# A change to a kernel

A Trainium2 kernel in raw Bass. Each change is traced through the code before it is run; then its result is given, and at the end why.

## The inputs

From the reference program:

~~~python
D_MODEL = 1024
BATCH = 1
SEQ = 256
DEPTH = 2
N_MIXERS = 4
D_FF = 2816
EPS = 1e-6
S5_GROUP = 16
S5_GROUPS = D_MODEL // S5_GROUP
S5_STATE = 64
DT_MIN = 1e-3
DT_MAX = 1e-1
CONV_W = 31
GM_CHUNK = 128
GM_E = 2 * D_MODEL
GM_HEADS = 8
HEAD_DIM = 64
AT_HEADS = D_MODEL // HEAD_DIM
PATTERNS = ((128, 1), (512, 4), (2048, 16))
N_PATTERNS = len(PATTERNS)
BLOCK = 128
NUM_BUCKETS = 32
MAX_DISTANCE = 2048
N_A_LAYERS = DEPTH // 2
N_B_LAYERS = DEPTH - N_A_LAYERS
ALPHA = (2.0 * DEPTH) ** 0.25
BETA = (8.0 * DEPTH) ** -0.25
LN_EPS = 1e-5
NEG_INF = -1e30
RET_HEADS = 4
RET_QK_DIM = D_MODEL // RET_HEADS
RET_V_DIM = 2 * D_MODEL // RET_HEADS
RET_CHUNK = 128
RET_IN = 2 * RET_HEADS * RET_QK_DIM + 2 * RET_HEADS * RET_V_DIM
NSA_HEADS = 16
NSA_GROUPS = 4
NSA_REP = NSA_HEADS // NSA_GROUPS
NSA_HEAD_DIM = D_MODEL // NSA_HEADS
N_BRANCH = 3
CMP_STRIDE = 16
CMP_LEN = 2 * CMP_STRIDE
CMP_HIDDEN = 256
SLC_BLOCK = 64
SLC_TOPK = 16
WINDOW = 512
Q_BLOCK = 128
PEER_HEADS = 8
def setup_inputs(seed=0):
    out = dict(first_inputs(seed))
    for name, value in second_inputs(seed + 1).items():
        if name != "x":
            out[name + "_2"] = value
    return out
def setup_inputs(seed=0):
    import zlib
    import numpy as np
    out = dict(_drawn_inputs(seed))
    spreads = {}
    factors = {'s5_a_re': 200.0,
     's5_b_glu': 8.0,
     'cv_b_in': 6.198,
     'cv_dw_b': 3.854,
     'cv_ln_b': 6.541,
     'cv_b_out': 4.499,
     'ada_b_2': 3.247,
     'kv_ada_b_2': 29.218,
     'cmp_pe_2': 8.0,
     'cmp_b1_2': 64.0,
     's5_a_im': 15.884,
     's5_log_dt': 15.933,
     's5_b_re': 23.762,
     's5_b_im': 24.406,
     's5_c_re': 23.658,
     's5_c_im': 24.693}
    for name, (base, spread) in spreads.items():
        noise = np.random.default_rng([zlib.crc32(name.encode()), seed]).standard_normal(out[name].shape)
        drawn = base * np.exp(spread * noise) if base else spread * noise
        out[name] = jnp.asarray(drawn.astype(out[name].dtype))
    for name, factor in factors.items():
        out[name] = (out[name] * factor).astype(out[name].dtype)
    return out
~~~

## The kernel

This version passes the check below. Parts that the changes do not touch are left out, as marked.

~~~python
# ... lines 1 to 4 stand in the diff
ALU = mybir.AluOpType
ACT = mybir.ActivationFunctionType
AX = mybir.AxisListType
F32 = mybir.dt.float32
F32R = mybir.dt.float32r
U32 = mybir.dt.uint32
I32 = mybir.dt.int32
P = 128
D = 1024
KC = D // P
T = 256
# ... lines 16 to 18 left out
RING = 4
# ... lines 20 to 25 left out
TAPS = 31
RH, RDK, RDV = 4, 256, 512
NG, NR, HD = 4, 4, 64
NH = NG * NR
CS, CL, CHID = 16, 32, 256
NCMP = T // CS - 1
# ... lines 32 to 38 stand in the diff
WARM, WARM_LN = 22, 24
# ... lines 40 to 46 stand in the diff
STEP = 4
NQ = T // STEP
MOD_BUFS = 4
# ... lines 50 to 66 left out
class Ring:
    def __init__(self, k, total):
# ... lines 69 to 71 left out
        self.lo_done = k.nc.alloc_semaphore("lo_done")
        self.used = k.nc.alloc_semaphore("used")
        self.early = k.nc.alloc_semaphore("early")
        self.issued = self.next = self.n_early = self.split_to = 0
    def take(self, n):
        first = self.next
        self.next += n
        return first
# ... lines 80 to 83 left out
    def wait_split(self, pe, n, half, i=0):
        pe.wait_ge(self.lo_done, 2 * n + half + 1 + 2 * RING * i)
    def wait_used(self, eng, n, more=0):
        eng.wait_ge(self.used, 2 * n + 2 + 2 * more)
    def split_hi(self, act, n, i=0, halves=(0, 1)):
        act.wait_ge(self.landed[n % RING], 16 * (n // RING + 1) + 16 * i)
        for half in halves:
            if not known(i) or n >= 2:
                act.wait_ge(self.used, 2 * n + half - HALVES + 1 + 2 * RING * i)
            act.activation(self.part(n, half, 0), self.raw(n, half), ACT.Copy).then_inc(self.hi_done, 1)
    def split_lo(self, v, n, i=0, halves=(0, 1)):
        for half in halves:
            v.wait_ge(self.hi_done, 2 * n + half + 1 + 2 * RING * i)
            v.tensor_tensor(self.part(n, half, 1), self.raw(n, half), self.part(n, half, 0).bitcast(F32),
                            ALU.subtract).then_inc(self.lo_done, 1)
    def lo_parts(self, eng, first, begin, end):
        if begin:
            eng.wait_ge(self.lo_done, 2 * (first + begin))
        def tile(f, j, i):
            self.split_lo(eng, first + begin + j, i)
        rounds(eng, end - begin, RING, tile)
    def stream(self, sp, early=(), late=()):
        for dst, src in early:
            sp.dma_start(dst, src).then_inc(self.early, 16)
            self.n_early += 16
        end = min(self.total, self.next + RING)
# ... lines 110 to 117 left out
        turns = (end - n - (2 * RING if late else 0)) // RING
# ... lines 119 to 123 left out
        for dst, src in late:
# ... lines 125 to 135 left out
def stage(k, names):
# ... lines 137 to 142 left out
        def _(pool):
            pool.drain()
    numbers = sorted(x.num for x in sems.values())
    begin = 0
    for at in range(1, len(numbers) + 1):
# ... lines 148 to 155 left out
        self.eng, self.sem, self.n = eng, sem, 0
# ... lines 157 to 164 left out
def known(v):
    return isinstance(v, int)
def rounds(eng, n, unroll, body):
# ... lines 168 to 174 left out
        first = full * unroll
    else:
        first = unroll
# ... lines 178 to 180 left out
    at = COLS[name]
    return k.cols[:, at + i:at + i + 1] if known(i) else k.cols[:, bass.ds(i + at, 1)]
def bc(ap, shape):
    return ap.broadcast_to(shape)
# ... lines 185 to 187 left out
        def _(sp):
            k.w.stream(sp)
        @block.tensor
        def _(pe):
            for c2 in range(KC // 2):
                for c in (2 * c2, 2 * c2 + 1):
                    for tt in range(TT):
                        at = (c % 2) * T + tt * P
                        last = pe.transpose(k.ps[:, 4 + c2, at:at + P], src[:, tt, c * P:(c + 1) * P], k.ident[:, :])
                last.then_inc(s["turned"], 1)
        two = lambda ap: ap.rearrange("p (c t) -> p c t", c=2)
        @block.scalar
        def _(act):
            for c2 in range(KC // 2):
                act.wait_ge(s["turned"], c2 + 1)
                act.activation(k.hT[:, 0, 2 * c2:2 * c2 + 2, :], two(k.ps[:, 4 + c2, :]), ACT.Copy).then_inc(s["hi"], 1)
        @block.vector
        def _(v):
            for c2 in range(KC // 2):
                v.wait_ge(s["hi"], c2 + 1)
                v.tensor_tensor(k.hT[:, 1, 2 * c2:2 * c2 + 2, :], two(k.ps[:, 4 + c2, :]),
                                k.hT[:, 0, 2 * c2:2 * c2 + 2, :].bitcast(F32), ALU.subtract)
def split_columns(k, src, n=KC):
    with stage(k, "hi") as (s, block):
        dst = [part(k, p, n, src.shape[2]) for p in range(2)]
        @block.sync
        def _(sp):
            k.w.stream(sp)
        @block.scalar
        def _(act):
            for h in range(2):
                c = slice(h * n // 2, (h + 1) * n // 2)
                act.activation(dst[0][:, c], src[:, c], ACT.Copy).then_inc(s["hi"], 1)
        @block.vector
        def _(v):
            for h in range(2):
                c = slice(h * n // 2, (h + 1) * n // 2)
                v.wait_ge(s["hi"], h + 1)
                v.tensor_tensor(dst[1][:, c], src[:, c], dst[0][:, c].bitcast(F32), ALU.subtract)
# ... lines 227 to 230 left out
        last = pe.matmul(out, a(x), b(y), start=start and x + y == 0, stop=stop and x == 1)
# ... lines 232 to 234 left out
        rows = out.rearrange("(a p) n -> p a n", p=P)
# ... lines 236 to 240 left out
        def _(sp):
            sp.dma_start(k.row[:, 0, :], k.dram["rows"][ROWS[ln_g]]).then_inc(s["g_in"], 16)
            sp.dma_start(k.row[:, 1, :], k.dram["rows"][ROWS[ln_b]]).then_inc(s["b_in"], 16)
            for n, (tt, cols) in enumerate(pieces):
                sp.wait_ge(s["finished"], n + 1)
                sp.dma_start(rows[:, tt, cols], k.x[:, tt, cols]).then_inc(s["out_done"], 16)
            sp.wait_ge(s["out_done"], 16 * len(pieces))
        @block.scalar
        def _(act):
            load_root_table(k, act)
            for tt in range(TT):
                act.wait_ge(s["moments"], tt + 1)
                act.activation(root(tt), aggr(tt)[:, 1:2], ACT.Sqrt, bias=k.eps[:, 2:3]).then_inc(s["rooted"], 1)
# ... lines 254 to 304 left out
        bank = (0, 1, 2, 2, 3, 3, 7, 7)
        turned = lambda kc: k.ps[:, bank[kc], (kc % 2) * T:(kc % 2) * T + T]
# ... lines 307 to 392 left out
        at = kc // 2 % 2 * T
# ... lines 394 to 403 left out
        half = lambda ap, h: ap[:, h * HALF:(h + 1) * HALF]
# ... lines 405 to 515 left out
    def __init__(self, k, src, other=None):
        self.k, self.src, self.other, self.more = k, src, other, None
    def enter(self, s, block, first, done):
        k, src, other = self.k, self.src, self.other
        @block.scalar
        def _(act):
            def gelu(kc):
                act.wait_ge(s["e_sum"], kc + 1)
                act.activation(src[:, kc, :], src[:, kc, :], ACT.Gelu_apprx_tanh).then_inc(s["e_func"], 1)
# ... lines 525 to 554 left out
def splitting(k, block, first, n, after=None, act_first=None, entry=None, ahead=0, beside=None):
# ... lines 556 to 596 left out
    half = quarter // 2
# ... lines 598 to 601 left out
        last = products(pe, out, lambda lo: k.w.part(n, half, lo)[:, q * P:(q + 1) * P],
                        lambda lo: k.hT[:, lo, kc, :], start=kc == 0, stop=kc == KC - 1)
# ... lines 604 to 606 left out
def column_product(k, pe, n, out, i=0, columns=None):
    for half in range(2):
# ... lines 609 to 616 left out
def paired_column_product(k, pe, n, out, i=0):
    for half in range(2):
        k.w.wait_split(pe, n, half, i)
        for q in range(KC // 2):
            kc = half * (KC // 2) + q
            hi, lo = (k.w.part(n, half, p)[:, q * P:(q + 1) * P] for p in range(2))
# ... lines 623 to 629 left out
def row_product(k, pe, n, out, lhsT, start, stop, i=0):
    for half in range(2):
        k.w.wait_split(pe, n, half, i)
        for tt in range(TT):
            last = products(pe, out(tt, half), lambda lo: lhsT(lo, tt), lambda lo: k.w.part(n, half, lo), start, stop)
        last.then_inc(k.w.used, 1)
def project_columns(k, n, evacuate, early=(), entry=None, ahead=0, finish=None):
    first = k.w.take(n)
    with stage(k, "stored " + (entry.sems if entry else "")) as (s, block):
# ... lines 639 to 641 left out
        def _(sp):
            k.w.stream(sp, early)
        @block.tensor
        def _(pe):
            def tile(f, j, i):
                if not known(f) or f >= 4:
                    pe.wait_ge(s["stored"], f - 3)
                column_product(k, pe, first + j, k.ps[:, 4 + j % 4, 0:T], i,
                               s["e_lo"] if entry and known(f) and f == 0 else None)
            rounds(pe, n, RING, tile)
# ... lines 652 to 660 left out
        beside = finished if finish else (lambda v, f: entry.rows(v, s, f)) if isinstance(entry, ModEntry) else None
        splitting(k, block, first, n, after, entry=entry, ahead=ahead, beside=beside)
def project_rows(k, groups=1, evacuate=None, start=True, stop=True, ahead=0, late=(), entry=None, beside=None):
    n = KC * groups
    first = k.w.take(n)
    with stage(k, "stored beside " + (entry.sems if entry else "")) as (s, block):
# ... lines 667 to 669 left out
        def _(sp):
            k.w.stream(sp, (), late)
# ... lines 672 to 689 left out
        splitting(k, block, first, n, after if evacuate else None, ahead=ahead, entry=entry,
                  beside=beside and (lambda v, f: beside(v, s["beside"], f)))
# ... lines 692 to 694 left out
        self.k, self.row, self.rows, self.n = k, first_row, rows, KC * rows
# ... lines 696 to 698 left out
        at = MOD_AT + D * (m % MOD_BUFS)
# ... lines 700 to 736 left out
class ModSums:
    def __init__(self, k, parts, kept, bank, norms, s):
        self.k, self.kept, self.bank, self.norms, self.s = k, kept, bank, norms, s
        self.rows = [(p.row + r, p.acc[r]) for p in parts for r in range(p.rows)]
        self.gates = [(n, row) for n, (row, acc) in enumerate(self.rows) if row in GATES]
        self.first = self.rows[0][0]
    def sums(self, pe, begin=0, end=None):
        k, n_rows = self.k, len(self.rows)
        end = n_rows if end is None else end
# ... lines 746 to 751 left out
    def turns(self, pe):
        k = self.k
        pe.wait_ge(self.s["m_out"], 2)
        for kc in range(KC):
            last = pe.transpose(k.ps[:, self.bank, kc * MOD_ROWS:(kc + 1) * MOD_ROWS], self.kept[:, kc * P:(kc + 1) * P],
                                k.ident[0:MOD_ROWS, 0:MOD_ROWS])
        last.then_inc(self.s["m_turned"], 1)
    def scalar(self, act, between=None):
        k = self.k
        for half in range(2):
# ... lines 762 to 765 left out
        for n, row in self.gates:
# ... lines 767 to 773 left out
    def stored(self, sp):
# ... lines 775 to 790 left out
            st.link(pool.tensor_tensor(gain, gain, of_ln("ln_g"), ALU.mult))
HELD_SEMS = "h_stored"
class HeldUps:
# ... lines 794 to 853 stand in the diff
    first = k.w.take(n_tiles)
    steady = first + 2 * ups
    BODY = 4
    done = k.w.split_before(first)
# ... lines 858 to 864 stand in the diff
        def _(sp):
            k.w.stream(sp, early, late)
        def turns(i):
            return i * (BODY * per // RING)
        @block.tensor
        def _(pe):
            def up(f, bank, n, i):
                if not known(f) or f >= 4:
                    pe.wait_ge(s["summed" if paired else "multiplied"], f - 3)
# ... lines 874 to 878 left out
            def down(f, buf, n, i, start=False, stop=False):
                pe.wait_ge(s["gated"], f + 1)
                row_product(k, pe, n, lambda tt, half: k.ps[:, 2 * tt + half, :],
                            lambda lo, tt: k.gatedT[:, buf, lo, tt * P:(tt + 1) * P], start, stop, turns(i))
            def both(g, j, i):
# ... lines 884 to 889 stand in the diff
            for f in (items - 2, items - 1):
                down(f, f % 2, first + n_tiles - items + f, 0, stop=f == items - 1)
        def splits_beside(eng, split, post, work, done):
            at = 0
            def some(n):
                nonlocal at
                for _ in range(n):
                    if at >= done:
                        split(eng, first + at, 0)
                    work(eng, at, s)
# ... lines 900 to 908 stand in the diff
            for n in range(done, 2 * ups):
                split(eng, first + n, 0)
            post(0, 0)
# ... lines 912 to 922 stand in the diff
                close(items - 1, items - 1)
            for n in range(2):
                split(eng, first + n_tiles - 2 + n, 0)
        @block.scalar
        def _(act):
            def item(f, j):
                if known(f) and f == 0:
                    k.w.wait_used(act, first + ups - 1)
                elif known(f) and f == 1:
                    k.w.wait_used(act, first + 2 * ups - 1)
                else:
                    k.w.wait_used(act, steady + ups - 1 - 2 * per, f * per)
                if not known(f) or f >= 2:
                    act.wait_ge(s["gated"], f - 1)
                if paired:
                    act.activation(k.acted[:, j % 2, :], k.ps[:, 4 + j % 4, T:2 * T], ACT.Copy).then_inc(s["low_out"], 1)
                else:
                    act.activation(k.acted[:, j % 2, :], k.ps[:, 4 + j % 4, 0:T], func).then_inc(s["activated"], 1)
            def close(f, j):
                act.wait_ge(s["summed"], f + 1)
                act.activation(k.acted[:, j % 2, :], k.acted[:, j % 2, :], func).then_inc(s["activated"], 1)
# ... lines 944 to 951 left out
        def _(v):
            def add(f, j):
                v.wait_ge(s["low_out"], f + 1)
                v.tensor_tensor(k.acted[:, j % 2, :], k.acted[:, j % 2, :], k.ps[:, 4 + j % 4, 0:T], ALU.add).then_inc(s["summed"], 1)
            def item(f, j):
                v.wait_ge(s["activated"], f + 1)
                v.tensor_tensor(k.acted[:, j % 2, :], k.acted[:, j % 2, :], factor(f, j % 4), ALU.mult).then_inc(s["multiplied"], 1)
            if beside:
                splits_beside(v, k.w.split_lo, item, beside.vector, done)
            else:
                splits(v, k.w.split_lo, add if paired else item, done, item if paired else None)
            if ahead:
                k.w.split_lo(v, first + n_tiles)
        @block.gpsimd
# ... lines 966 to 971 stand in the diff
                                   ALU.subtract).then_inc(s["gated_hi"], 1)
                pool.wait_ge(s["gated_hi"], f + 1)
                pool.tensor_tensor(k.gatedT[:, j % 2, 1, :], k.acted[:, j % 2, :], k.gatedT[:, j % 2, 0, :].bitcast(F32),
                                   ALU.subtract).then_inc(s["gated"], 1)
# ... lines 976 to 978 left out
def ffn(k, i, j, entry, early=(), beside=None, ahead=1):
    gated_mlp(k, FF // P, 2, ACT.Silu, lambda f, b: k.ps[:, 4 + b, T:2 * T], early, beside=beside, entry=entry, ahead=ahead,
              late=row_loads(k, f"post{i}{2 * j}") if ahead else ())
# ... lines 982 to 985 left out
class ScanLayout:
    def __init__(self, k):
        big = k.big
        of_tiles = lambda at: big[:, at:at + 4096].rearrange("p (s m) -> p s m", s=ST)
        self.into = [of_tiles(2048 + 4096 * n) for n in range(2)]
        self.turned = [of_tiles(10240 + 4096 * n) for n in range(2)]
# ... lines 992 to 1000 left out
        acted = k.acted[:, :, :].rearrange("p b t -> p (b t)")
        self.skip = [acted, picks[:, 0:512]]
        self.mult = picks[:, 512:768]
        self.work = [big[:, 0:512], big[:, 512:1024], acted]
        self.z = [big[:, 1024:1536], big[:, 1536:2048]]
class ScanTables:
    sems = "bc_in dt_exp mag_exp red sines zeroed table summed placed"
    def __init__(self, k):
        big = k.big
        self.k, self.par, self.at = k, s5_par(k), ScanLayout(k)
# ... lines 1011 to 1052 left out
        for dst, at, h in self.places[b]:
# ... lines 1054 to 1062 left out
    def work(self, v, s):
        k, par, at = self.k, self.par, self.at
        st = Steps(v, s["table"])
        q = lambda n: par[:, n, :]
        tt = lambda o, a, b, op: st.link(v.tensor_tensor(q(o), q(a), q(b), op))
# ... lines 1068 to 1156 left out
        for n in range(6):
            m = 1 << n
            lo, hi = slice(0, m), slice(m, 2 * m)
# ... lines 1160 to 1186 left out
    at = ScanLayout(k)
    into, turned, outof, inner, chunks = at.into, at.turned, at.outof, at.inner, at.chunks
    cols_of = lambda name, n: k.cols[:, COLS[name]:COLS[name] + n]
    first = k.w.take(KC)
    entry = Entry(k, 1, True, 0.5)
# ... lines 1192 to 1195 left out
        def _(sp):
            k.w.stream(sp)
# ... lines 1198 to 1216 left out
        splitting(k, block, first, KC, after, entry=entry)
# ... lines 1218 to 1221 left out
        def _(act):
            act.wait_ge(s["stored"], KC)
            for n in range(0, 16, 2):
                act.wait_ge(s["g_turned"], n + 1)
                act.activation(*put(n), ACT.Copy).then_inc(s["g_act"], 1)
                act.activation(*moves(KC - 2)[n], ACT.Copy)
        @block.vector
        def _(v):
            v.wait_ge(s["stored"], KC)
            for n in range(1, 16, 2):
                v.wait_ge(s["g_turned"], n + 1)
                v.tensor_copy(*put(n)).then_inc(s["g_dve"], 1)
                v.tensor_copy(*moves(KC - 2)[n])
# ... lines 1235 to 1245 left out
    groups = ST // 4
    with stage(k, "v_ready v_read dve mult_ready zed by_sin s_real s_ready m_ready m_zeroed m_stored y_ready y_read") as (s, block):
        @block.sync
        def _(sp):
            k.w.stream(sp)
# ... lines 1251 to 1391 left out
    project_rows(k, ahead=1, late=row_loads(k, "post01"), entry=SplitEntry(k, yT))
# ... lines 1393 to 1396 left out
def conv(k, mods):
    big = k.big
# ... lines 1399 to 1415 left out
    entry = Entry(k, 4, True, 0.5)
    n_tiles = 2 * KC
    first = k.w.take(n_tiles)
    done = k.w.split_before(first)
    names = "stored zero_v zero_p gated_v gated_p tap_v product tap_p diagonal tap_t chunk_v chunk_p chunk_t mean_in centred squared_ var_in rooted inverse normed "
    with stage(k, names + Entry.sems + " " + MOD_SEMS) as (s, block):
# ... lines 1422 to 1425 left out
        def _(sp):
            k.w.stream(sp)
            mod.stored(sp)
# ... lines 1429 to 1434 left out
            pe.wait_ge(s["stored"], n_tiles)
# ... lines 1436 to 1460 left out
            def store(f):
                c, gate = f // 2, f % 2
                k.w.wait_used(act, first + f)
                act.activation((g if gate else a)[:, c, :], k.ps[:, 4 + f % 4, 0:T], ACT.Sigmoid if gate else ACT.Identity,
                               bias=col(k, "cv_b_in", c + KC * gate)).then_inc(s["stored"], 1)
# ... lines 1466 to 1568 left out
        def _(pool):
# ... lines 1570 to 1577 left out
            for m, c in enumerate(CONV_GPSIMD):
                acc = lambda p, m=m: sums_p[:, 2 * (m % 2) + p, :]
                for i in range(2, TAPS):
# ... lines 1581 to 1584 left out
                    dst = z[:, c, :] if i == TAPS - 1 else acc(i % 2)
# ... lines 1586 to 1591 left out
    project_rows(k, ahead=1, late=row_loads(k, "post11", "cv_b_out"), entry=SplitEntry(k, sq))
def retention(k, mods):
    big = k.big
# ... lines 1595 to 1601 left out
    half = view(22528, 4, T)
    project_columns(k, 16, lambda act, f, ps: act.activation(raw[:, f, :], ps, ACT.Copy),
                    [(dec, k.dram["decay"]), (rope, k.dram["rope"])], entry=ModEntry(k, N_RET, ln=False, coef=0.5))
    def store(act, g, tt, h, ps):
        cols = slice((g % 2) * 1024 + h * 512, (g % 2) * 1024 + h * 512 + 512)
        if g < 2:
            return act.activation(val[:, tt, cols], ps, ACT.Copy)
        return act.activation(gate[:, tt, cols], ps, ACT.Silu)
# ... lines 1610 to 1623 left out
    project_rows(k, 4, store, ahead=1, beside=rotate)
    retention_core(k, mods, qk, val, gate, dec)
def retention_core(k, mods, qk, val, gate, dec):
    big = k.big
# ... lines 1628 to 1631 left out
    first = k.w.take(n_tiles)
# ... lines 1633 to 1639 left out
    bank = lambda h, tt: 4 + 2 * (h % 2) + tt
    columns = lambda h, tt: out[:, tt, 512 * h:512 * h + 512]
    def turned(kc):
        return k.ps[:, bank(kc // 4, kc % 4 // 2), kc % 2 * T:kc % 2 * T + T]
    names = "scored decayed summed moments rooted inverted centred scaled turned hi lo dve " + MOD_SEMS
    with stage(k, names) as (s, block):
        mod = ModSums(k, mods, k.tmp[0:MOD_ROWS, 0, :], 0, (N_PEER1,), s)
        @block.sync
        def _(sp):
            k.w.stream(sp, (), ln_loads(k, 2, "00"))
            mod.stored(sp)
# ... lines 1651 to 1705 left out
        def _(act):
# ... lines 1707 to 1720 left out
            def weights(begin, end):
                for f in range(max(begin, done), end):
                    k.w.split_hi(act, first + f)
# ... lines 1724 to 1739 left out
        def _(pool):
            for f in range(done, 2):
                k.w.split_lo(pool, first + f)
            mod.gpsimd(pool)
            for f in range(2, n_tiles + 1):
                k.w.split_lo(pool, first + f)
        @block.vector
        def _(v):
# ... lines 1748 to 1751 left out
            def moments(h):
# ... lines 1753 to 1763 left out
                for tt in range(TT):
                    v.scalar_tensor_tensor(columns(h, tt), k.ps[:, bank(h, tt), :], aggr(h, tt)[:, 0:1],
                                           gate[:, tt, 512 * h:512 * h + 512], ALU.subtract, ALU.mult).then_inc(s["centred"], 1)
# ... lines 1767 to 1769 left out
            def columns_lo(h):
                for kc in range(4 * h, 4 * h + 4):
                    v.wait_ge(s["hi"], 2 * (kc // 2) + 2)
                    v.tensor_tensor(k.hT[:, 1, kc % KC, :], turned(kc), k.hT[:, 0, kc % KC, :].bitcast(F32),
                                    ALU.subtract).then_inc(s["lo"], 1)
            moments(0)
            moments(1)
            columns_lo(0)
            columns_lo(1)
            moments(2)
# ... lines 1780 to 1785 stand in the diff
    keys = big[:, 4096:6144].rearrange("p (c n) -> p c n", c=16)
    sc_ = big[:, 6144:10240].rearrange("p (t c n) -> p t c n", t=TT, c=16)
    comb = big[:, 10240:10240 + TT * PH * N_PAIRS].rearrange("p (r n) -> p r n", n=N_PAIRS)
# ... lines 1789 to 1803 left out
    W = big.rearrange("p (i t) -> p i t", i=PK)
    one1 = k.tmp[:, 0, :].rearrange("p (g q i) -> p g q i", g=2, q=4)
    one2 = k.tmp[:, 1, :].rearrange("p (g q i) -> p g q i", g=2, q=4)
# ... lines 1807 to 1822 stand in the diff
            for tt in range(TT):
                for g in range(4):
                    if tt:
                        pe.wait_ge(s["stored"], g + 1)
# ... lines 1827 to 1829 left out
                    last.then_inc(s["scored"], 1)
            beside.tensor(pe)
            pe.wait_ge(s["picked"], 1)
            for w in range(3):
# ... lines 1834 to 1839 stand in the diff
                if n == 4:
                    beside.scalar(act, 0, 1)
                act.wait_ge(s["scored"], n + 1)
                act.activation(sc_[:, n // 4, 4 * (n % 4):4 * (n % 4) + 4, :].rearrange("p c n -> p (c n)"),
                               k.ps[:, n % 4, :], ACT.Copy).then_inc(s["stored"], 1)
            beside.scalar(act, 1, HELD_EXP)
            act.wait_ge(s["maxed"], 1)
# ... lines 1847 to 1852 stand in the diff
            def best16(rows, stored=None):
                for n, (r, vo, io) in enumerate(rows):
                    if stored is not None and n % 4 == 0:
                        v.wait_ge(s["stored"], stored + n // 4 + 1)
                    st.done(v.max(vo[:, 0:8], r))
                st.wait()
# ... lines 1859 to 1888 left out
            v.tensor_tensor(cvf, cvf, bc(sm[:, 0:16].unsqueeze(2), [P, TT * PH, PTOP]), ALU.subtract).then_inc(s["maxed"], 1)
# ... lines 1890 to 1908 left out
            select(1, ALU.is_equal, k.iota[:, 0:PTOP], lambda tt: sif[:, tt].rearrange("p (h c) n -> p c h n", c=2)[:, 1])
            st.wait()
            v.wait_ge(s["exped"], 1)
            st.link(v.tensor_reduce(sm[:, 16:32], cvf, AX.X, ALU.add))
# ... lines 1913 to 1949 stand in the diff
                last = eng.tensor_scalar(one2[:, g % 2, q, :], src, pick_at(1, t), pick_at(2, t), ALU.is_equal, ALU.mult)
            return last
        @block.vector
        def _(v):
            def weigh(g):
# ... lines 1955 to 1967 stand in the diff
                t4 = k.pickT[:, 0, STEP * g:STEP * g + STEP]
                v.tensor_tensor(one1[:, g % 2], bc(iota.unsqueeze(1), [P, STEP, P]), bc(t4.unsqueeze(2), [P, STEP, P]),
                                ALU.is_equal).then_inc(s["first"], 1)
                second(v, iota, g, ON_VECTOR).then_inc(s["second_v"], 1)
# ... lines 1972 to 1983 stand in the diff
                second(pool, k.iota[:, :], g, on_gpsimd(g)).then_inc(s["second_p"], 1)
                if g % 4 in (1, 2) and g // 4 + 1 < EXTRA:
                    k.w.split_lo(pool, extra + g // 4 + 1, 0, (g % 4 - 1,))
        @block.tensor
        def _(pe):
            for g in range(groups):
                e = g // 4
                pe.wait_ge(s["second_v"], g + 1)
                pe.wait_ge(s["second_p"], g + 1)
                pe.wait_ge(s["second_a"], with_scalar(g))
                if g >= 4:
                    pe.wait_ge(s["weighted"], g - 3)
                for q in range(STEP):
                    last = pe.matmul(k.ps[:, g % 4, q * P:(q + 1) * P], one2[:, g % 2, q, :], one1[:, g % 2, q, :],
                                     start=True, stop=True)
                last.then_inc(s["scattered"], 1)
# ... lines 2000 to 2017 stand in the diff
                for q in on_scalar(g):
                    act.activation(one2[:, g % 2, q, :], k.iota[:, :], ACT.Abs, bias=negated_at(0, g * STEP + q)).then_inc(s["far"], 1)
                if g >= 2:
                    store(g - 2)
                act.wait_ge(s["far"], with_scalar(g))
                for q in on_scalar(g):
                    t = g * STEP + q
# ... lines 2025 to 2040 stand in the diff
    big = k.big
    kvs = big[:, 0:2048].rearrange("p (c t) -> p c t", c=8)
# ... lines 2043 to 2053 left out
    project_columns(k, 16, keep, entry=ModEntry(k, N_KV, more=(N_NSA, other_columns(k))), ahead=1)
    first = k.w.take(4)
    with stage(k, "blocked") as (s, block):
        @block.sync
        def _(sp):
            k.w.stream(sp)
# ... lines 2060 to 2073 left out
        splitting(k, block, first, 4, after, ahead=1)
        @block.vector
        def _(v):
            for c in range(2):
                for m in range(16):
                    v.tensor_scalar(blk[:, c, m, :].rearrange("p (g n) -> p g n", g=NG),
                                    kvs[:, 4 * c:4 * c + 4, 2 * m:2 * m + CS * (NCMP - 1) + 1:CS],
                                    col(k, "cmp_pe", 16 * c + m), None, ALU.add).then_inc(s["blocked"], 1)
    first = k.w.take(8)
# ... lines 2083 to 2088 left out
        def _(sp):
            sp.dma_start(w2k, k.dram["cmp_w2k"]).then_inc(s["w2_in"], 16)
            sp.dma_start(w2v, k.dram["cmp_w2v"]).then_inc(s["w2_in"], 16)
            k.w.stream(sp)
# ... lines 2093 to 2160 left out
def nsa(k):
    big = k.big
# ... lines 2163 to 2180 left out
    first = k.w.take(1)
    gate = lambda qt: gates[:, qt, :].rearrange("p (h b) -> p b h", b=3)
    items = [(qt, h) for qt in (1, 0) for h in range(NH)]
    n_items = len(items)
    wide = lambda qt: P * (qt + 1)
    rows = lambda h: slice(64 * (h % 2), 64 * (h % 2) + 64)
# ... lines 2187 to 2189 left out
    split = k.w.split_before(first)
# ... lines 2191 to 2194 left out
        def _(sp):
            k.w.stream(sp)
# ... lines 2197 to 2388 left out
    project_rows(k, ahead=1, late=ln_loads(k, 10, "10"), entry=SplitEntry(k, oT))
# ... lines 2390 to 2401 left out
        k.big_t = sb("big", [P, PK * T])
        k.big = k.big_t[:, :]
        k.ident = sb("ident", [P, P])
        k.iota = sb("iota", [P, P])
        k.acted = sb("acted", [P, 2, T])
        k.gatedT = sb("gatedT", [P, 2, 2, T], F32R)
        k.pickT = sb("pickT", [P, 3, T])
# ... lines 2409 to 2415 left out
        k.ps = ctx.enter_context(nc.psum_tensor("ps", [P, 8, 512], F32))
        k.row = k.big[:, 24576:26624].rearrange("p (a n) -> p a n", a=2)
# ... lines 2418 to 2425 left out
            def _(act):
                par = s5_par(k)
                for n in (A_RE, A_IM, DT):
                    act.dma_start(par[:, n, :], dram["s5_par"][n]).then_inc(s["par_in"], 16)
                act.wait_ge(s["in_"], 64)
                act.activation(k.c_act[:, :], k.cols[:, COLS["c"]:COLS["c"] + KC], ACT.Silu)
                act.wait_ge(s["par_in"], 48)
# ... lines 2433 to 2443 left out
            def _(pool):
                pool.memset(ScanLayout(k).turned[1], 0.0)
                pool.memset(ScanLayout(k).outof[0][:, 0:ST // 2, :], 0.0)
            @block.sync
            def _(sp):
                sp.dma_start(k.x[:, :, :], k.dram["x_in"].rearrange("(a p) n -> p a n", p=P)).then_inc(s["in_"], 16)
                sp.dma_start(k.cols[:, :], k.dram["cols_in"]).then_inc(s["in_"], 16)
                sp.dma_start(k.ident[:, :], k.dram["ident_in"]).then_inc(s["in_"], 16)
                sp.dma_start(k.iota[:, :], k.dram["iota_in"]).then_inc(s["in_"], 16)
                k.w.stream(sp)
                sp.wait_ge(s["in_"], 64)
# ... lines 2455 to 2498 left out
    both = column_tiles(a["cv_w_in"][0])
# ... lines 2500 to 2529 left out
    rows = [a["norm_post"].reshape(6, D), a["cv_b_out"].reshape(1, D)]
# ... lines 2531 to 2533 left out
    rows = np.concatenate(rows)
# ... lines 2535 to 2580 left out
~~~

## The check

Each version is built for the chip and then run in the instruction-level simulator with its race detector on. The run must end, and the outputs must be finite and agree with the reference within bounds. A version can fail by a data race, a semaphore race, a deadlock, NaN or inf, wrong values, a read of memory that it has not written, or a refusal by the build. The simulator fills memory that was never written with NaN and refuses most reads of bytes that still belong to an earlier tile. The race detector takes semaphore waits and drains, with what follows from them, as order. Queue order serves between TensorE's matmuls and transposes, except in the row-tile case below; on another engine it does not order a compute instruction's write after an earlier compute instruction's read, whatever the distance. It also counts as data races, when nothing orders them, two engines on one PSUM bank and 32-partition quadrant, reads included; two matmuls from different row tiles of one tiling mode into one bank and quadrant; and two Pool instructions in which different Q7 cores both read or both write the same 16 partitions, the cores being counted from each operand's start partition. A wait on an engine's compute instruction covers its earlier compute instructions. Most reads of SBUF or PSUM bytes last written under another tensor's name are refused, padding included.

## Change 1, to the kernel above

~~~diff
--- before.py
+++ after.py
@@ -1,4 +1,4 @@
-from contextlib import ExitStack, contextmanager
+from contextlib import ExitStack, contextmanager, nullcontext
 import numpy as np
 import concourse.bass as bass
 from concourse import mybir
@@ -32,7 +32,7 @@
 PH, PK, PTOP = 8, 128, 16
 ON_VECTOR, ON_GPSIMD, ON_SCALAR = (0, 1), (2,), (3,)
 HELD = 40
-EXTRA = 16
+EXTRA = 17
 KEPT = HELD + EXTRA
 PAIRS = ((0, 1, 16), (1, 2, 8), (3, 2, 4), (5, 3, 2), (8, 8, 1))
 N_PAIRS = sum(na * nb for _, na, nb in PAIRS)
@@ -40,7 +40,6 @@
 GATES = (2, 5, 10, 13)
 N_RET, N_PEER0, N_KV, N_NSA, N_PEER1 = range(5)
 NORMS = ((1, 0, None), (4, 3, 0), (7, 6, 1), (9, 8, 1), (12, 11, 2))
-HELD_POOL = 36
 HELD_EXP = 28
 STATE, GH = 64, 16
 ST = D // GH * STATE // P
@@ -794,60 +793,68 @@
     def __init__(self, k, n, func, dst, bank, s):
         self.k, self.n, self.func, self.dst, self.bank, self.s = k, n, func, dst, bank, s
         self.first = k.w.take(n)
-    def tensor(self, pe):
+    def tensor(self, pe, last=False):
         def item(f, j, i):
             if not known(f) or f >= 2:
                 pe.wait_ge(self.s["h_stored"], f - 1)
-            column_product(self.k, pe, self.first + j, self.k.ps[:, self.bank + j % 2, 0:T], i)
-        rounds(pe, self.n, RING, item)
+            column_product(self.k, pe, self.first + j, self.k.ps[:, self.bank + (j + 1) % 2, 0:T], i)
+        if not last:
+            rounds(pe, self.n - 1, RING, item)
+        else:
+            item(self.n - 1, (self.n - 1) % RING, (self.n - 1) // RING)
     def store(self, act, f):
         self.k.w.wait_used(act, self.first + f)
-        act.activation(self.dst[:, f, :], self.k.ps[:, self.bank + f % 2, 0:T], self.func).then_inc(self.s["h_stored"], 1)
+        act.activation(self.dst[:, f, :], self.k.ps[:, self.bank + (f + 1) % 2, 0:T], self.func).then_inc(self.s["h_stored"], 1)
     def scalar(self, act, begin, end):
         for f in range(begin, end):
             self.k.w.split_hi(act, self.first + f)
             if f >= 1:
                 self.store(act, f - 1)
-        if end == self.n:
-            self.store(act, self.n - 1)
     def lo_parts(self, eng, begin, end):
         self.k.w.lo_parts(eng, self.first, begin, end)
-def held_downs(k, items, src):
+def held_downs(k, items, src, s, block, lo_in_order, summed, ready, gelus, weights):
     first = k.w.take(items)
-    with stage(k, "gated_hi gated") as (s, block):
-        @block.sync
-        def _(sp):
-            k.w.stream(sp)
-        @block.tensor
-        def _(pe):
-            def item(f, j, i):
-                pe.wait_ge(s["gated"], f + 1)
-                row_product(k, pe, first + j, lambda tt, half: k.ps[:, 2 * tt + half, :],
-                            lambda lo, tt: k.gatedT[:, j % 2, lo, tt * P:(tt + 1) * P], known(f) and f == 0, False, i)
-            rounds(pe, items, RING, item)
-        @block.scalar
-        def _(act):
-            def item(f, j, i):
-                k.w.split_hi(act, first + j, i)
-            rounds(act, items, RING, item)
-        @block.vector
-        def _(v):
-            def item(f, j, i):
-                k.w.split_lo(v, first + j, i)
-            rounds(v, items, RING, item)
-        @block.gpsimd
-        def _(pool):
-            def item(f, j):
-                if f >= 2:
-                    k.w.wait_used(pool, first + f - 2)
-                a = src(f)
-                pool.tensor_tensor(k.gatedT[:, j % 2, 0, :], a, bc(k.iota[:, 0:1], [P, T]), ALU.subtract).then_inc(s["gated_hi"], 1)
-                pool.wait_ge(s["gated_hi"], f + 1)
-                pool.tensor_tensor(k.gatedT[:, j % 2, 1, :], a, k.gatedT[:, j % 2, 0, :].bitcast(F32),
-                                   ALU.subtract).then_inc(s["gated"], 1)
-            for f in range(items):
-                item(f, f % 2)
-def gated_mlp(k, items, ups, func, factor, early=(), start=True, beside=None, entry=None, ahead=0, late=()):
+    @block.sync
+    def _(sp):
+        k.w.stream(sp)
+    @block.tensor
+    def _(pe):
+        def item(f, j, i):
+            if known(f) and f == 0:
+                summed(pe)
+            pe.wait_ge(s["held"], f + 1)
+            row_product(k, pe, first + j, lambda tt, half: k.ps[:, 2 * tt + half, :],
+                        lambda lo, tt: k.gatedT[:, j % 2, lo, tt * P:(tt + 1) * P], known(f) and f == 0, False, i)
+        rounds(pe, items, RING, item)
+    @block.scalar
+    def _(act):
+        def item(f, j, i):
+            if known(f):
+                gelus(act, f)
+            k.w.split_hi(act, first + j, i)
+        rounds(act, items, RING, item)
+    @block.vector
+    def _(v):
+        def item(f, j, i):
+            k.w.split_lo(v, first + j, i)
+            if known(f):
+                weights(v, f)
+        lo_in_order(v)
+        rounds(v, items, RING, item)
+    @block.gpsimd
+    def _(pool):
+        def item(f, j):
+            if f >= 2:
+                k.w.wait_used(pool, first + f - 2)
+            ready(pool, f)
+            a = src(f)
+            pool.tensor_tensor(k.gatedT[:, j % 2, 0, :], a, bc(k.iota[:, 0:1], [P, T]), ALU.subtract).then_inc(s["held_hi"], 1)
+            pool.wait_ge(s["held_hi"], f + 1)
+            pool.tensor_tensor(k.gatedT[:, j % 2, 1, :], a, k.gatedT[:, j % 2, 0, :].bitcast(F32),
+                               ALU.subtract).then_inc(s["held"], 1)
+        for f in range(items):
+            item(f, f % 2)
+def gated_mlp(k, items, ups, func, factor, early=(), start=True, beside=None, entry=None, ahead=0, late=(), within=None, ready=None):
     paired = ups == 1
     per = ups + 1
     n_tiles = per * items
@@ -858,7 +865,7 @@
     done_hi = max(done, 2) if entry else done
     k.w.split_to = first + n_tiles + ahead
     names = ["activated multiplied gated_hi gated" + (" low_out summed" if paired else "")] + [x.sems for x in (beside, entry) if x]
-    with stage(k, " ".join(names)) as (s, block):
+    with (nullcontext(within) if within else stage(k, " ".join(names))) as (s, block):
         if entry:
             entry.enter(s, block, first, done)
         @block.sync
@@ -884,6 +891,8 @@
                 n = steady + j * per
                 up(g + 2, (j + 2) % 4, n, i)
                 down(g, j % 2, n + ups, i, start=start and known(g) and g == 0)
+            if ready:
+                ready(pe)
             up(0, 0, first, 0)
             up(1, 1, first + ups, 0)
             rounds(pe, items - 2, BODY, both)
@@ -900,9 +909,10 @@
                     at += 1
             some(2 * ups)
             post(0, 0)
+            some(1)
             for g in range(items - 2):
                 post(g + 1, (g + 1) % BODY)
-                some(per)
+                some(per - 1 if g == 0 else per)
             post(items - 1, (items - 1) % BODY)
             some(2)
         def splits(eng, split, post, done, close=None):
@@ -912,11 +922,16 @@
             if close:
                 close(0, 0)
             def one(g, j, i):
+                early = known(g) and g == 0
+                if early:
+                    split(eng, steady, 0)
                 post(g + 1, j + 1)
-                for u in range(per):
+                if not early:
+                    split(eng, steady + j * per, turns(i))
+                if close:
+                    close(g + 1, j + 1)
+                for u in range(1, per):
                     split(eng, steady + j * per + u, turns(i))
-                    if close and u == 0:
-                        close(g + 1, j + 1)
             rounds(eng, items - 2, BODY, one)
             post(items - 1, items - 1)
             if close:
@@ -966,6 +981,8 @@
         def _(pool):
             def item(f, j, i):
                 pool.wait_ge(s["multiplied"], f + 1)
+                if known(f) and f == 0 and within:
+                    k.w.wait_used(pool, first - 1)
                 if not known(f) or f >= 2:
                     k.w.wait_used(pool, steady + per - 1 - 2 * per, f * per)
                 pool.tensor_tensor(k.gatedT[:, j % 2, 0, :], k.acted[:, j % 2, :], bc(k.iota[:, 0:1], [P, T]),
@@ -1780,6 +1797,9 @@
             moments(3)
             columns_lo(2)
             columns_lo(3)
+PEER_SEMS = ("scored stored dve maxed exped picked turned picks_in " + HELD_SEMS +
+             " placed first second_v second_p second_a far scattered act_stored weighted extra_done extra_gelu extra_weighted"
+             " held_hi held activated multiplied gated_hi gated low_out summed")
 def peer(k, layer, norm, late, ahead):
     big = k.big
     qT = big[:, 0:4096].rearrange("p (c t) -> p c t", c=16)
@@ -1807,16 +1827,16 @@
     func = ACT.Gelu_apprx_tanh
     project_columns(k, 16, lambda act, f, ps: act.activation(qT[:, f, :], ps, ACT.Copy),
                     [(keys, k.dram["peer_keys"][layer])], entry=ModEntry(k, norm))
-    with stage(k, "scored stored dve maxed exped picked turned " + HELD_SEMS) as (s, block):
+    iota = k.ps[:, 7, 0:P]
+    with stage(k, PEER_SEMS) as (s, block):
         beside = HeldUps(k, HELD, func, W[:, PK - HELD:, :], 6, s)
-        extra = k.w.take(1)
+        extra = k.w.take(EXTRA)
         @block.sync
         def _(sp):
             k.w.stream(sp)
         @block.gpsimd
         def _(pool):
-            beside.lo_parts(pool, 0, HELD_POOL)
-            pool.wait_ge(k.w.lo_done, 2 * (beside.first + HELD))
+            beside.lo_parts(pool, 0, HELD)
             k.w.split_lo(pool, extra)
         @block.tensor
         def _(pe):
@@ -1834,6 +1854,7 @@
                 for tt in range(TT):
                     last = pe.transpose(k.ps[:, w, tt * P:(tt + 1) * P], pick[:, w, tt, :], k.ident[:, :])
             last.then_inc(s["turned"], 1)
+            beside.tensor(pe, True)
         @block.scalar
         def _(act):
             for n in range(8):
@@ -1847,6 +1868,7 @@
             act.activation(cv, cv, ACT.Exp).then_inc(s["exped"], 1)
             beside.scalar(act, HELD_EXP, HELD)
             k.w.split_hi(act, extra)
+            beside.store(act, HELD - 1)
         @block.vector
         def _(v):
             st = Steps(v, s["dve"])
@@ -1913,37 +1935,44 @@
             st.link(v.reciprocal(sm[:, 16:32], sm[:, 16:32]))
             v.tensor_tensor(pick[:, 2].rearrange("p t (h n) -> p (t h) n", h=PH), cvf,
                             bc(sm[:, 16:32].unsqueeze(2), [P, TT * PH, PTOP]), ALU.mult).then_inc(s["picked"], 1)
-            beside.lo_parts(v, HELD_POOL, HELD)
             v.wait_ge(s["turned"], 1)
-            v.tensor_copy(k.pickT[:, :, :], k.ps[:, 0:3, 0:T])
-            v.tensor_scalar(k.acted[:, :, :], k.ps[:, 1:3, 0:T], -1.0, None, ALU.mult)
-    groups = T // 4
-    def pick_at(row, t):
-        return k.pickT[:, row, t:t + 1] if known(t) else k.pickT[:, row, bass.ds(t, 1)]
-    def negated_at(row, t):
-        return k.acted[:, row, t:t + 1] if known(t) else k.acted[:, row, bass.ds(t, 1)]
-    def tokens(g, rows):
-        return W[:, rows, STEP * g:STEP * g + STEP]
-    def whole_from(e):
-        return min(groups, STEP * e + 5)
-    def unheld(g):
-        return PK - HELD - sum(whole_from(e) <= g for e in range(EXTRA))
-    def on_gpsimd(g):
-        return (2, 3) if g % 4 == 0 else (2,)
-    def on_scalar(g):
-        return () if g % 4 == 0 else (3,)
-    def with_scalar(g):
-        return sum(len(on_scalar(n)) for n in range(g + 1))
-    k.w.take(EXTRA - 1)
-    with stage(k, "placed first second_v second_p second_a far scattered act_stored weighted extra_done extra_gelu extra_weighted") as (s, block):
-        iota = k.ps[:, 7, 0:P]
+            v.tensor_copy(k.pickT[:, :, :], k.ps[:, 0:3, 0:T]).then_inc(s["picks_in"], 1)
+            v.wait_ge(s["h_stored"], HELD - 1)
+            v.tensor_copy(iota, k.iota[:, :]).then_inc(s["placed"], 1)
+            v.tensor_scalar(k.acted[:, :, :], k.ps[:, 1:3, 0:T], -1.0, None, ALU.mult).then_inc(s["picks_in"], 1)
+        groups = T // 4
+        def pick_at(row, t):
+            return k.pickT[:, row, t:t + 1] if known(t) else k.pickT[:, row, bass.ds(t, 1)]
+        def negated_at(row, t):
+            return k.acted[:, row, t:t + 1] if known(t) else k.acted[:, row, bass.ds(t, 1)]
+        def tokens(g, rows):
+            return W[:, rows, STEP * g:STEP * g + STEP]
+        def whole_from(e):
+            return min(groups, STEP * e + 5)
+        def unheld(g):
+            return PK - HELD - sum(whole_from(e) <= g for e in range(EXTRA))
+        def on_gpsimd(g):
+            return (2, 3) if g % 4 == 0 else (2,)
+        def on_scalar(g):
+            return () if g % 4 == 0 else (3,)
+        def with_scalar(g):
+            return sum(len(on_scalar(n)) for n in range(g + 1))
         def bank(e):
             return k.ps[:, 4 + e % 3, 0:T]
         def scattered(g):
             return k.ps[:, g % 4, :].rearrange("p (q i) -> p i q", q=STEP)
-        @block.sync
-        def _(sp):
-            k.w.stream(sp)
+        def gelu(act, e):
+            k.w.wait_used(act, extra + e)
+            at = STEP * whole_from(e)
+            last = act.activation(bank(e)[:, 0:at], bank(e)[:, 0:at], func)
+            if at < T:
+                last = act.activation(W[:, PK - HELD - 1 - e, at:], bank(e)[:, at:], func)
+            last.then_inc(s["extra_gelu"], 1)
+        def weigh_extra(v, e):
+            v.wait_ge(s["extra_gelu"], e + 1)
+            v.wait_ge(s["act_stored"], whole_from(e))
+            dst = W[:, PK - HELD - 1 - e, 0:STEP * whole_from(e)]
+            v.tensor_tensor(dst, dst, bank(e)[:, 0:STEP * whole_from(e)], ALU.mult).then_inc(s["extra_weighted"], 1)
         def second(eng, src, g, qs):
             for q in qs:
                 t = g * STEP + q
@@ -1955,13 +1984,8 @@
                 v.wait_ge(s["act_stored"], g + 1)
                 dst = tokens(g, slice(unheld(g), PK))
                 v.tensor_tensor(dst, dst, scattered(g)[:, unheld(g):, :], ALU.mult).then_inc(s["weighted"], 1)
-            def weigh_extra(e):
-                v.wait_ge(s["extra_gelu"], e + 1)
-                v.wait_ge(s["act_stored"], whole_from(e))
-                dst = W[:, PK - HELD - 1 - e, 0:STEP * whole_from(e)]
-                v.tensor_tensor(dst, dst, bank(e)[:, 0:STEP * whole_from(e)], ALU.mult).then_inc(s["extra_weighted"], 1)
-            v.tensor_copy(iota, k.iota[:, :]).then_inc(s["placed"], 1)
             v.wait_ge(s["placed"], 1)
+            v.wait_ge(s["picks_in"], 2)
             for g in range(groups):
                 if g >= 2:
                     v.wait_ge(s["scattered"], g - 1)
@@ -1972,12 +1996,12 @@
                 if g >= 2:
                     weigh(g - 2)
                 if g >= 7 and g % 4 == 3:
-                    weigh_extra((g - 7) // 4)
+                    weigh_extra(v, (g - 7) // 4)
             for g in (groups - 2, groups - 1):
                 weigh(g)
-            weigh_extra(EXTRA - 1)
         @block.gpsimd
         def _(pool):
+            pool.wait_ge(s["picks_in"], 1)
             for g in range(groups):
                 if g >= 2:
                     pool.wait_ge(s["scattered"], g - 1)
@@ -2000,18 +2024,15 @@
                 if g % 4 == 0 and e >= 3:
                     pe.wait_ge(s["extra_weighted"], e - 2)
                 column_quarter(k, pe, extra + e, bank(e), g % 4)
+            pe.wait_ge(s["extra_weighted"], EXTRA - 3)
+            for quarter in range(4):
+                column_quarter(k, pe, extra + EXTRA - 1, bank(EXTRA - 1), quarter)
         @block.scalar
         def _(act):
             def store(g):
                 act.wait_ge(s["scattered"], g + 1)
                 act.activation(tokens(g, slice(0, unheld(g))), scattered(g)[:, 0:unheld(g), :], ACT.Copy).then_inc(s["act_stored"], 1)
-            def gelu(e):
-                k.w.wait_used(act, extra + e)
-                at = STEP * whole_from(e)
-                last = act.activation(bank(e)[:, 0:at], bank(e)[:, 0:at], func)
-                if at < T:
-                    last = act.activation(W[:, PK - HELD - 1 - e, at:], bank(e)[:, at:], func)
-                last.then_inc(s["extra_gelu"], 1)
+            act.wait_ge(s["picks_in"], 2)
             for g in range(groups):
                 if g >= 2:
                     act.wait_ge(s["scattered"], g - 1)
@@ -2025,16 +2046,35 @@
                     act.activation(one2[:, g % 2, q, :], one2[:, g % 2, q, :], ACT.Relu, bias=pick_at(2, t),
                                    scale=negated_at(1, t)).then_inc(s["second_a"], 1)
                 if g >= 6 and g % 4 == 2:
-                    gelu(g // 4 - 1)
+                    gelu(act, g // 4 - 1)
                 if g % 4 in (0, 1) and g // 4 + 1 < EXTRA:
                     k.w.split_hi(act, extra + g // 4 + 1, 0, (g % 4,))
             for g in (groups - 2, groups - 1):
                 store(g)
-            gelu(EXTRA - 1)
-    def weight(f, b):
-        return W[:, f, :] if known(f) else big[:, bass.ds(f * T, T)]
-    held_downs(k, KEPT, lambda f: weight(f + PK - HELD if f < HELD else f - HELD + PK - KEPT, 0))
-    gated_mlp(k, PK - KEPT, 1, func, weight, start=False, ahead=ahead, late=late)
+            gelu(act, EXTRA - 2)
+        def weight(f, b):
+            return W[:, f, :] if known(f) else big[:, bass.ds(f * T, T)]
+        def held_row(f):
+            return weight(f + PK - HELD if f < HELD else f - HELD + PK - KEPT, 0)
+        def last_gelu(act, f):
+            if f == 1:
+                gelu(act, EXTRA - 1)
+        def last_weights(v, f):
+            if f < 2:
+                weigh_extra(v, EXTRA - 2 + f)
+        def lo_in_order(v):
+            v.wait_ge(k.w.lo_done, 2 * (extra + EXTRA))
+        def scatter_read(pe):
+            pe.wait_ge(s["weighted"], groups)
+        def row_ready(pool, f):
+            if f == 0:
+                pool.wait_ge(s["weighted"], groups)
+            if f == HELD:
+                pool.wait_ge(s["extra_weighted"], EXTRA)
+        def extras_read(pe):
+            pe.wait_ge(s["extra_weighted"], EXTRA)
+        held_downs(k, KEPT, held_row, s, block, lo_in_order, scatter_read, row_ready, last_gelu, last_weights)
+        gated_mlp(k, PK - KEPT, 1, func, weight, start=False, ahead=ahead, late=late, within=(s, block), ready=extras_read)
 def other_columns(k):
     return k.big[:, 18432:20480].rearrange("p (c t) -> p c t", c=KC)
 def shared_kv(k):
~~~

### Trace

1. Hunks in order.
- `nullcontext` is imported.
- `EXTRA` goes 16 → 17, so `KEPT` = 57 and `PK - KEPT` = 71.
- `HELD_POOL` is removed.
- `HeldUps`: tile f goes to bank `6 + (f+1) % 2`; tile 39 is issued separately; the last `store` moves out. `held_downs` joins the caller's block with `held`, `held_hi` and five hooks.
- `gated_mlp` gains `within` and `ready`; `splits_beside` and `splits` reorder splits around `post`; Pool gains `wait_used(pool, first - 1)`.
- `PEER_SEMS` merges four stages of `peer`, so three stage ends go.
- `take(EXTRA)` at once; Pool makes all 40 lo parts; TensorE runs tile 39 after the transposes; ScalarE stores 39 after `split_hi(extra)`.
- VectorE adds `picks_in`, moves the `iota` copy into bank 7 behind `h_stored >= 39`; `gelu` and `weigh_extra` are hoisted.
- Group loops wait on `picks_in`; TensorE adds extra 16; `gelu(16)`, `weigh_extra(15)` and `weigh_extra(16)` move into the downs.

2. Held banks. f=0 uses bank 7, f=1 bank 6, f=38 bank 7, f=39 bank 6. The last call is `item(39, 3, 9)`: tile `first+3` at turn 9, bank `6 + 4 % 2` = 6, and `store(39)` reads `6 + 40 % 2` = 6. It waits `h_stored >= 38`, the store of tile 37, the earlier user of bank 6. The `iota` write to bank 7 follows `h_stored >= 39`, the store of tile 38; TensorE's tile 39 is on another bank. `rounds` with 39 items is left out.

3. Split order. `lo_done` is a plain count. Pool now makes lo parts 0..39, then extra 0, then extras 1..16 (`g // 4 + 1 < 17` reaches g = 61, 62), each gated by `hi_done`. The removed Pool wait on `lo_done` served the hand-over from VectorE, which is gone. VectorE starts again only behind `lo_done >= 2 * (extra + EXTRA)`. ScalarE splits extra 16 at g = 60, 61. `split_hi(extra)` needs `used >= 2n + half - HALVES + 1`; `HALVES` is left out. It stands before `store(39)`, and the earlier `split_hi(39)` before `store(38)` has the same shape, so no cycle shows.

4. Scatter into banks 0..3 without the stage end. TensorE at g=0 waits `second_v >= 1` and `second_p >= 1`. VectorE's loop starts behind `placed >= 1` and `picks_in >= 2`, so both reads of `k.ps[:, 0:3]` have completed. ScalarE last read banks 0..3 in its `stored` copies, which VectorE waited for in `best16`. Bank 6 is next written by extra 2 (`4 + 2 % 3`) at g=8, which waits `second_a >= 6`; those ScalarE instructions follow `store(39)`, and a wait covers earlier ones.

5. `W` rows, ScalarE side. Tile 39 goes to `W[:, 127]`. VectorE's `weigh(0)` reads rows 88..127 behind `act_stored >= 1`, incremented after `store(39)` on the same queue. `store(0)` writes rows 0..87, columns 0:4, over `qT`, `keys`, `sc_`, `comb`. It waits `scattered >= 1`, which follows `second_v`, after all of VectorE's selection, and TensorE's score matmuls. That reuse of `big` is closed by `act.wait_ge(s["scattered"], g + 1)`.

6. Extras. `whole_from(14)` = 61, `whole_from(15)` = `whole_from(16)` = 64. In the loops `gelu` runs e=0..14 (g=6..62) and `weigh_extra` e=0..14 (g=7..63). Extra 16 uses bank 5 after `extra_weighted >= 14`, that is e=13, the previous user of bank 5. `gelu(15)` follows the loop and `gelu(16)` comes at f=1 of the downs; with `at` = 256 neither writes `W`. Rows 72 and 71 are filled wholly by `store`, since `unheld(63)` = 88 − 15 = 73. The `extra_gelu` counts stay in order 1..17. The hooks need f=0 and f=1 known; `first = unroll` suggests a peeled first round, the rest is left out. ScalarE does `split_hi(first)`, then `gelu(16)`, which needs only `used` of extra 16. VectorE does `split_lo(first+1)` behind a `hi_done` that follows it. No cycle.

7. Downs. f<40 reads row f+88; f=40..56 reads row f − 40 + 71 = 71..87. Pool waits `weighted >= 64` at f=0 and `extra_weighted >= 17` at f=40. TensorE's `start` matmul into banks 0..3 waits `weighted >= 64`; `weigh(63)` itself followed `act_stored >= 64`, covering ScalarE's reads of those banks. `gatedT` reuse waits `used` of tile f−2. These waits close each access.

8. `gated_mlp` within the block: 71 items, `per` = 2, 142 tiles, `steady = first + 2`. `up(0)` and `up(1)` write banks 4 and 5 after `extra_weighted >= 17`; banks 6 and 7 (the `iota` reads) precede that on VectorE. Pool at f=0 waits `used >= 2*(first-1) + 2`, all downs finished, so `gatedT` slots 0 and 1 are free. The semaphore names used here are unused earlier in the stage. `factor` reads rows 0..70, written by `store`; `activated` follows on ScalarE. ScalarE overwrites `k.acted` behind `wait_used(act, first)`; the earlier reads through `negated_at` were covered by TensorE's `second_a >= 48` wait, and TensorE's later `used` carries that order. `rounds` now gets 69 items with unroll 4; its remainder code is left out.

9. Reordered splits. In `one`, g=0 splits `steady`, posts 1, closes 1, splits `steady+1`; g=1 posts 2, splits `steady+2`, closes 2, splits `steady+3`. Every tile is split once in ascending order, so `hi_done` and `lo_done` counts hold. In `splits_beside`, 1 + (per − 1) = per. `post(1)` waits for up 1, already split; the earlier split of `steady` needs `used` only from earlier tiles. No new cycle.

10. `one1` and `one2` in `k.tmp`, and Pool's entry. Pool waits `picks_in >= 1` only: the `pickT` copy, which follows all selection instructions on VectorE, so any use of `k.tmp` there is covered. In `second` Pool reads `k.iota` and `pickT` only. Both `picks_in` increments come from VectorE; the Trainium skill's PSUM page states that its queue is strict FIFO, so value 1 belongs to the copy. VectorE's own write of `one1` at g=0 follows its waits on `placed` and `picks_in`. The `k.acted` write reads banks 1, 2 while TensorE writes bank 6 and ScalarE reads bank 6: disjoint.

11. Total tiles and the stream. After `project_columns`, `peer` takes 40 + 17 + 57 + 142 = 256, as before (40 + 16 + 56 + 144). The order changes: consumed are 40 ups, 17 ups, 57 downs, then the paired pattern. The host code that orders the weight stream is left out; whether it derives from `HELD`, `EXTRA`, `KEPT` cannot be read, and the diff does not touch it. SP's first `stream` call runs with `next` after 57 tiles, later calls continue in queue order; its slot waits are left out.

12. Resources. The merged stage holds 28 semaphores; the Trainium skill's overview gives 256 per core. SBUF does not grow. Several rolled loops now share one block per engine; register use is not printed.

13. Weighing. No printed access lacks an order and no wait cycle was found. The riskiest new access is the `iota` copy into bank 7 while held products still run, closed by `v.wait_ge(s["h_stored"], HELD - 1)` together with the bank flip that sends tile 39 to bank 6. Remaining risk lies in left-out lines: `rounds` remainders, `stream`, the selection code and the host weight order. The version is expected to pass.

Verdict before the run: it passes the check (chance of passing: 62 in 100).

### Result

The version passed the check. It also gave the right result on a Trainium2 chip.

## Why change 1 passed

A near version failed with a data race:

~~~text
PsumBankConflict: PSUM bank conflict (core 0): PE WRITE(ps) and the earlier DVE WRITE(ps) both use PSUM bank 7, partitions 0-31, and nothing orders them: the earlier instruction is DVE instruction #1614 and engine PE is only synchronized with DVE instructions through #1613.
Prior Instruction I-15969 : DVE TensorCopy out=[dt.float32@ps_set+3840:[[4096, 128], [1, 128]]] in=[dt.float32@iota_set:[[128, 128], [1, 128]]]  update:S[placed_16]++1
[cut]
~~~

From that version to this one:

~~~diff
--- before.py
+++ after.py
@@ -798,5 +798,5 @@
             if not known(f) or f >= 2:
                 pe.wait_ge(self.s["h_stored"], f - 1)
-            column_product(self.k, pe, self.first + j, self.k.ps[:, self.bank + j % 2, 0:T], i)
+            column_product(self.k, pe, self.first + j, self.k.ps[:, self.bank + (j + 1) % 2, 0:T], i)
         if not last:
             rounds(pe, self.n - 1, RING, item)
@@ -805,5 +805,5 @@
     def store(self, act, f):
         self.k.w.wait_used(act, self.first + f)
-        act.activation(self.dst[:, f, :], self.k.ps[:, self.bank + f % 2, 0:T], self.func).then_inc(self.s["h_stored"], 1)
+        act.activation(self.dst[:, f, :], self.k.ps[:, self.bank + (f + 1) % 2, 0:T], self.func).then_inc(self.s["h_stored"], 1)
     def scalar(self, act, begin, end):
         for f in range(begin, end):
@@ -1828,5 +1828,5 @@
     project_columns(k, 16, lambda act, f, ps: act.activation(qT[:, f, :], ps, ACT.Copy),
                     [(keys, k.dram["peer_keys"][layer])], entry=ModEntry(k, norm))
-    iota = k.ps[:, 7, T:T + P]
+    iota = k.ps[:, 7, 0:P]
     with stage(k, PEER_SEMS) as (s, block):
         beside = HeldUps(k, HELD, func, W[:, PK - HELD:, :], 6, s)
@@ -1873,5 +1873,4 @@
         def _(v):
             st = Steps(v, s["dve"])
-            v.tensor_copy(iota, k.iota[:, :]).then_inc(s["placed"], 1)
             def best16(rows, stored=None):
                 for n, (r, vo, io) in enumerate(rows):
@@ -1939,4 +1938,6 @@
             v.wait_ge(s["turned"], 1)
             v.tensor_copy(k.pickT[:, :, :], k.ps[:, 0:3, 0:T]).then_inc(s["picks_in"], 1)
+            v.wait_ge(s["h_stored"], HELD - 1)
+            v.tensor_copy(iota, k.iota[:, :]).then_inc(s["placed"], 1)
             v.tensor_scalar(k.acted[:, :, :], k.ps[:, 1:3, 0:T], -1.0, None, ALU.mult).then_inc(s["picks_in"], 1)
         groups = T // 4
~~~

The place most exposed is PSUM bank 7, which the held products and the `iota` copy now use inside one stage. In the near version the copy `v.tensor_copy(iota, k.iota[:, :])` stood first on VectorE and wrote `k.ps[:, 7, T:T + P]`, while TensorE wrote `0:T` of banks 6 and 7 for the held tiles. The columns were disjoint, but the rule is per bank and 32-partition quadrant. The check states it, and so does the Trainium skill, "PSUM — Partial Sum Buffer": two engines on one bank and quadrant collide even at different addresses. The message names I-15969, the copy that updates `placed_16`, as DVE instruction #1614, with PE synchronized only through #1613. It does not print the PE write; likely it is the product of tile 1, which `self.bank + j % 2` puts in bank 7.

This version moves the copy behind `v.wait_ge(s["h_stored"], HELD - 1)`. The value 39 is reached by `store(38)`, which itself waits `wait_used` on tile 38. With `(j + 1) % 2`, tile 38 is the last in bank 7 and tile 39 goes to bank 6. Without that flip tile 39 would write bank 7 with no order against the copy (not run). In the old kernel a stage end separated the two. The chip run also gave the right result.

The trace in hindsight. Step 2 decided it: tile 38 in bank 7, tile 39 in bank 6, and the copy behind `h_stored >= 39`, the pair of lines the near version lacked. Step 12 miscounts: `PEER_SEMS` names 29 semaphores (8, `h_stored`, 12 and 8), not 28. That is still far below 256, so the verdict does not change. Steps 2, 6 and 8 rested on the left-out body of `rounds`, step 3 on `HALVES`, step 11 on the host weight order and the slot waits of `stream`, step 12 on unprinted register use. The result settles these for this version: the remainders of 39, 57 and 69 items run, f=0 and f=1 reach the hooks, the weight order matches 40 + 17 + 57 + 142 = 256 tiles, and the stage builds with its 29 semaphores.

To carry over. When stages are merged and a VectorE write into PSUM lands in a stage where matmuls alternate between banks, find the last matmul and the last ScalarE read of that bank and check that a wait covers both. Disjoint columns of the same bank and quadrant do not count as separation.
